# A change to a kernel

A Trainium2 kernel in raw Bass. Each change is traced through the code before it is run; then its result is given, and at the end why.

## The inputs

From the reference program:

~~~python
D_MODEL = 1024
BATCH = 1
SEQ = 256
DEPTH = 1
LRU_W = 256
LRU_BLOCKS = 4
LRU_BLOCK_W = LRU_W // LRU_BLOCKS
LRU_C = 8.0
CONV_W = 4
MLSTM_HEADS = 4
MLSTM_HEAD_DIM = 64
MLSTM_W = MLSTM_HEADS * MLSTM_HEAD_DIM
MLSTM_CHUNK = 64
SB_HEADS = 4
SB_HEAD_DIM = 64
SB_W = SB_HEADS * SB_HEAD_DIM
SB_BLOCK = 128
FF = ((8 * D_MODEL // 3 + 255) // 256) * 256
EPS = 1e-6
SPLIT_SIZES = (LRU_W, LRU_W, 2 * MLSTM_W, MLSTM_W, MLSTM_W, MLSTM_HEADS, MLSTM_HEADS,
               SB_W, SB_W, SB_W, D_MODEL, D_MODEL, D_MODEL)
IN_COLS = sum(SPLIT_SIZES)
MIX_WIDTH = D_MODEL
HEAD_DIM = 64
A_WIDTH = D_MODEL // 4
B_WIDTH = D_MODEL // 2
C_WIDTH = D_MODEL // 4
A_HEADS = A_WIDTH // HEAD_DIM
B_HEADS = B_WIDTH // HEAD_DIM
C_GROUPS = C_WIDTH // HEAD_DIM
IN_COLS_2 = 2 * A_WIDTH + 3 * B_WIDTH + 2 * C_WIDTH
CHUNK = 128
MOBA_BLOCK = 256
MOBA_TOPK = 3
Q_BLK = 64
CONV_WIDTH = 31
MEM_LEN = 256
X_HEADS = 4
X_HEAD_DIM = D_MODEL // X_HEADS
D_FF = 4 * D_MODEL
def setup_inputs(seed=0):
    out = dict(first_inputs(seed))
    for name, value in second_inputs(seed + 1).items():
        if name != "x":
            out[name + "_2"] = value
    return out
def setup_inputs(seed=0):
    import zlib
    import numpy as np
    out = dict(_drawn_inputs(seed))
    spreads = {}
    factors = {'norm_mix_g': 3.277,
     'lru_ba': 8.0,
     'lru_bx': 8.0,
     'mlstm_ig_b': 8.0,
     'norm_ffn_g': 3.388,
     'gate_ln_g_2': 3.015,
     'gate_ln_b_2': 7.552,
     'b_s_2': 5.675,
     'b_dw_2': 2.877,
     'conv_gn_b_2': 5.012}
    for name, (base, spread) in spreads.items():
        noise = np.random.default_rng([zlib.crc32(name.encode()), seed]).standard_normal(out[name].shape)
        drawn = base * np.exp(spread * noise) if base else spread * noise
        out[name] = __import__('jax').numpy.asarray(drawn.astype(out[name].dtype))
    for name, factor in factors.items():
        out[name] = (out[name] * factor).astype(out[name].dtype)
    return out
~~~

## The kernel

This version passes the check below. Parts that the changes do not touch are left out, as marked.

~~~python
from contextlib import ExitStack
import math
import concourse.bass as bass
from concourse import mybir
P = 128
T = 256
TT = T // P
D = 1024
KD = D // P
F1 = 2816
F2 = 4096
NB = 512
EPS = 1e-6
RAW = 3
SPLIT = 3
ARENA = 17466
LEAD = 2
# ... lines 18 to 24 left out
VEC_A = [("norm_mix_g", 8), ("norm_ffn_g", 8), ("pre_mix_g_2", 8), ("mem_g_2", 8), ("pre_x_g_2", 8),
         ("pre_ffn_g_2", 8), ("lru_ba", 2), ("lru_bx", 2), ("lru_lambda", 2), ("conv_lru_w", 8),
         ("conv_mlstm_w", 16), ("b_dw_2", 2), ("conv_gn_g_2", 2), ("conv_gn_b_2", 2), ("b_s_2", 4)]
VEC_OFF = {}
_n = 0
for _name, _rows in VEC_A:
    VEC_OFF[_name] = _n
    _n += _rows
VEC_ROWS = _n
DW_TAPS = 31
DW_ROWS = 2 * DW_TAPS
# ... lines 36 to 83 left out
class Semaphores:
    def __init__(self, new):
        self.act_h = new("act_h")
        self.act_hl = new("act_hl")
        self.act_step = new("act_step")
        self.bias_in = new("bias_in")
# ... lines 90 to 93 left out
        self.dist = new("dist")
# ... lines 95 to 100 stand in the diff
        self.gn_sd = new("gn_sd")
        self.gn_sq = new("gn_sq")
# ... lines 103 to 110 left out
        self.ident = new("ident")
# ... lines 112 to 125 left out
        self.lru_in = new("lru_in")
# ... lines 127 to 141 left out
        self.m_yb = new("m_yb")
# ... lines 143 to 148 stand in the diff
        self.mo_o = new("mo_o")
# ... lines 150 to 154 left out
        self.pool_step = new("pool_step")
# ... lines 156 to 174 left out
        self.vec_in = new("vec_in")
        self.vec_out = new("vec_out")
        self.vec_turned = new("vec_turned")
# ... lines 178 to 180 left out
        self.w_used = new("w_used")
# ... lines 182 to 199 left out
        self.y_a = new("y_a")
        self.y_b = new("y_b")
        self.y_c = new("y_c")
# ... lines 203 to 207 left out
def two_blocks(nc, w, out):
    groups, chunks = plan_weights(w)
    n_groups = len(groups)
    ctx = ExitStack()
# ... lines 212 to 217 stand in the diff
        act_h = sb("act_h", [P, KD, T], F32R)
        act_l = sb("act_l", [P, KD, T], F32R)
        hid_h = [sb(f"hid_h{i}", [P, 4, T], F32R) for i in range(2)]
        hid_l = [sb(f"hid_l{i}", [P, 4, T], F32R) for i in range(2)]
        hid1_h = [sb(f"hid1_h{i}", [P, 2, T], F32R) for i in range(2)]
        hid1_l = [sb(f"hid1_l{i}", [P, 2, T], F32R) for i in range(2)]
        x = sb("x", [P, TT, D])
        xn = sb("xn", [P, TT, D])
        diag = sb("diag", [P, TT, P])
        row_g = sb("row_g", [P, D])
        vec_rows = sb("vec_rows", [P, P])
        dw_rows = sb("dw_rows", [P, P])
        vec = sb("vec", [P, VEC_ROWS])
        dw = sb("dw", [P, DW_ROWS])
        ident = sb("ident", [P, P])
        block_mean = sb("block_mean", [P, P])
        if_bias = sb("if_bias", [4, 2])
        neg_half = sb("neg_half", [P, 4])
# ... lines 236 to 241 left out
        arena = sb("arena", [P, ARENA])
        top = [0]
        def carve(*shape):
# ... lines 245 to 251 left out
                a = a.rearrange("p (a b c) -> p a b c", a=shape[0], b=shape[1])
# ... lines 253 to 258 stand in the diff
        s_k = carve(2, T)
        s_v = carve(TT, T)
# ... lines 261 to 271 left out
        era = top[0]
# ... lines 273 to 277 left out
        top1 = top[0]
        top[0] = era
        sb_a = carve(4, DIAG)
        top[0] = max(top[0], top1)
# ... lines 282 to 287 stand in the diff
        h_val = carve(2 * T)
        top[0] = 0
# ... lines 290 to 308 left out
        top[0] = attn
        post_junk = carve(TT, D)
        top[0] = attn
# ... lines 312 to 314 left out
        bank = [ctx.enter_context(nc.psum_tensor(f"bank{i}", [P, NB], F32)) for i in range(8)]
        sem = Semaphores(lambda name: ctx.enter_context(nc.semaphore(name)))
# ... lines 317 to 319 left out
        def low_sem(g):
            return sem.low_by_pool if g % 2 else sem.low_by_dve
        def before(g):
            return g // 2 + 1
        def part(tiles, g):
            _, view, nk, width = groups[g]
            return tiles[g % len(tiles)][:, :].rearrange("p (k n) -> p k n", n=view)[:, 0:nk, 0:width]
        def split_of(kt, is_mem):
# ... lines 328 to 341 stand in the diff
        X_READY_END = 4 + 4 + 2 + 3 * TT
# ... lines 343 to 345 left out
        class Count:
            def __init__(self):
                self.steps, self.counts, self.used, self.pairs = 0, {}, 0, 0
            def seen(self, name, n=1):
                self.counts[name] = self.counts.get(name, 0) + n
                return self.counts[name]
            def step(self):
                self.steps += 1
                return self.steps
# ... lines 355 to 357 left out
            def groups_of(self, key, mode):
                for g, kts in chunks[key]:
                    yield g, kts
                    self.used += 1
# ... lines 362 to 368 stand in the diff
                for src, row, n, d, c, cw in dmas:
                    sp.dma_start(tile[:, 0:n, d:d + cw],
                                 src[row:row + n * P, c:c + cw].rearrange("(k p) n -> p k n", p=P))\
                      .then_inc(raw_in[g % RAW], 16)
            for t in range(TT):
                sp.wait_ge(sem.x_ready, X_READY_END - TT + 1 + t)
                sp.dma_start(out[t * P:(t + 1) * P, :], x[:, t, :]).then_inc(sem.stored, 16)
            sp.wait_ge(sem.stored, 16 * TT)
        @block.gpsimd
        def _(pool):
            me = Count()
            split = [0]
            def split_low(upto):
                while split[0] < min(upto, n_groups):
                    g = split[0]
                    split[0] += 1
                    if g % 2 == 0:
                        continue
                    pool.wait_ge(sem.w_high, g + 1)
                    if g >= SPLIT:
                        pool.wait_ge(sem.w_used, g - SPLIT + 1)
                    pool.tensor_tensor(part(low, g), part(raw, g), f32(part(high, g)), ALU.subtract)\
                        .then_inc(sem.low_by_pool, 1)
            def rsqrt(k, t, halves):
                v = var[:, 2 * k + t:2 * k + t + 1]
                if halves:
                    pool.tensor_scalar(v, sums[:, t, 0:1], sums[:, t, 1:2], EPS, ALU.add, ALU.add)\
                        .then_inc(sem.pool_step, 1)
                else:
                    pool.tensor_scalar(v, sums[:, t, 0:1], EPS, None, ALU.add).then_inc(sem.pool_step, 1)
                pool.wait_ge(sem.pool_step, me.step())
                pool.tensor_tensor(rstd[:, 2 * k + t:2 * k + t + 1], v, neg_half[:, 0:1], ALU.pow)\
                    .then_inc(sem.rstd, 1)
            def setup():
                pool.memset(ident[:, :], 0.0).then_inc(sem.pool_step, 1)
# ... lines 404 to 418 stand in the diff
                                   pattern=[[-1, P]], channel_multiplier=1).then_inc(sem.consts, 1)
                pool.memset(neg_one, -1.0).then_inc(sem.consts, 1)
                pool.memset(head_row[0:4], 0.0).then_inc(sem.pool_step, 1)
                pool.wait_ge(sem.pool_step, me.step())
                pool.affine_select(out=head_row[0:4], in_=head_row[0:4], compare_op=ALU.not_equal, fill=1.0, base=0,
                                   pattern=[[-1, 4], [0, P]], channel_multiplier=1).then_inc(sem.consts, 1)
                pool.memset(block_mean[:, :], 0.0).then_inc(sem.pool_step, 1)
                pool.wait_ge(sem.pool_step, me.step())
# ... lines 427 to 430 left out
            def norm(n):
                for t in range(TT):
                    pool.wait_ge(sem.sumsq, me.seen("sumsq", {FINAL: 2, 1: 3 - 2 * t}.get(n, 1)))
                    rsqrt(n, t, n in (FINAL, 1))
# ... lines 435 to 446 left out
            def block2_masks():
# ... lines 448 to 455 left out
                pool.wait_ge(sem.pool_step, me.step())
# ... lines 457 to 460 left out
            def ln_rstd():
                pool.wait_ge(sem.ln_stat, me.seen("ln_stat", 2))
                v = tiny[:, 17:20:2]
# ... lines 464 to 469 stand in the diff
                    rsqrt(POST + i, t, True)
            def ahead_of(key, mode):
                for g, _ in me.groups_of(key, mode):
# ... lines 473 to 478 stand in the diff
            ahead_of("vo", "T")
            ahead_of("sqk", "C")
            mlstm_cols()
            ahead_of(("gate", 0), "T")
# ... lines 483 to 487 left out
            norm(3)
            ahead_of(("gate", 4), "T")
# ... lines 490 to 495 stand in the diff
            n1 = F1 // 256
# ... lines 497 to 534 left out
        def _(act):
            me = Count()
            split = [0]
            def f(dst, src, func, **k):
                return act.activation(dst, src, func, **k)
            def split_high(upto):
                while split[0] < min(upto, n_groups):
                    g = split[0]
                    split[0] += 1
                    act.wait_ge(raw_in[g % RAW], arrived(g))
                    if g >= SPLIT:
                        act.wait_ge(sem.w_used, g - SPLIT + 1)
                    f(part(high, g), part(raw, g), ACT.Copy).then_inc(sem.w_high, 1)
# ... lines 548 to 567 stand in the diff
                f(tiny[:, 0:2], lam, ACT.Abs).then_inc(sem.act_step, 1)
                act.wait_ge(sem.act_step, me.step())
                f(tiny[:, 2:4], tiny[:, 0:2], ACT.Exp, scale=-1.0).then_inc(sem.lam_e, 1)
            def square(src, t, c, junk, done):
                f(junk, src, ACT.Square, scale=1 / math.sqrt(D), accum_out=sums[:, t, c:c + 1]).then_inc(done, 1)
            def norm_stat(n):
                if n in (1, FINAL):
                    me.seen("tile0_used")
                if n == 1:
                    for c in range(2):
                        for t in range(TT):
                            act.wait_ge(sem.x_ready, me.seen("x_ready"))
                            cut = slice(c * NB, (c + 1) * NB)
                            square(x[:, t, cut], t, c, xn[:, t, cut], sem.sumsq)
                elif n == FINAL:
                    for t in range(TT):
                        for c in range(2):
                            act.wait_ge(sem.x_ready, me.seen("x_ready"))
                            cut = slice(c * NB, (c + 1) * NB)
# ... lines 587 to 605 left out
            def norm_split(n):
                if n != 3:
                    act.wait_ge(sem.w_used, me.used)
                for q in range(4):
                    act.wait_ge(sem.turned, me.seen("turned"))
                    for k in range(2):
                        kt = 2 * q + k
                        ins = f(split_of(kt, n == 3)[0], bank[4 + q][:, k * T:(k + 1) * T], ACT.Copy,
                                scale=col(NORM_GAIN[n], kt))
                    ins.then_inc(sem.act_h, 1)
            def norm(n):
                norm_stat(n)
                norm_split(n)
# ... lines 619 to 669 left out
            def lru_scan():
                act.wait_ge(sem.lru_gelu, me.seen("lru_gelu"))
                f(xa, xa, ACT.Tanh, scale=SQRT_2_PI).then_inc(sem.lru_tg, 1)
# ... lines 673 to 689 left out
            def sb_scores():
# ... lines 691 to 696 left out
                f(flat(sb_a), flat(sb_a), ACT.Exp, scale=-1.0).then_inc(sem.act_step, 1)
                act.wait_ge(sem.act_step, me.step())
                f(flat(sb_a), flat(sb_a), ACT.Ln, bias=1.0).then_inc(sem.sb_ln, 1)
# ... lines 700 to 702 left out
                    f(sb_a[:, h, :], bank[4 + h][:, 0:DIAG], ACT.Exp).then_inc(sem.sb_a, 1)
# ... lines 704 to 715 stand in the diff
                    act.wait_ge(sem.turned, me.seen("turned"))
                    f(flat(act_h[:, 2 * q:2 * q + 2, :]), bank[4 + q][:, :], ACT.Copy, scale=0.5)\
                        .then_inc(sem.act_h, 1)
            def hidden1(c):
                act.wait_ge(sem.w_used, me.used)
                b0, _ = me.pair()
                f(h_act, b0[:, :], ACT.Tanh, scale=0.5).then_inc(sem.hid_t, 1)
                act.wait_ge(sem.hid_a, me.seen("hid_a", 1))
                f(flat(hidden_of(c, True)[0]), h_val, ACT.Copy).then_inc(sem.hid_h, 1)
            def hidden2(c):
                act.wait_ge(sem.w_used, me.used)
                for b in range(2):
                    src = me.pair()[b]
# ... lines 729 to 759 left out
            def moba_turned():
# ... lines 761 to 769 stand in the diff
                act.wait_ge(sem.gn_y, me.seen("gn_y"))
                f(flat(act_h[:, 6:8, :]), cx, ACT.Copy, scale=0.5).then_inc(sem.act_h, 1)
            def post_in(c):
                for t, b in enumerate(me.pair()):
                    if c == 1 and t == 0:
                        act.wait_ge(sem.tile0_used, me.seen("tile0_used"))
                    else:
                        act.wait_ge(sem.w_used, me.used)
# ... lines 778 to 797 left out
            def x_out():
                act.wait_ge(sem.w_used, me.used)
                for q in range(4):
                    act.wait_ge(sem.x_o, me.seen("x_o"))
                    f(flat(act_h[:, 2 * q:2 * q + 2, :]), bank[4 + q][:, :], ACT.Copy).then_inc(sem.act_h, 1)
            def ahead_of(key, mode):
                for g, _ in me.groups_of(key, mode):
                    split_high(g + LEAD + 1)
            def ahead_of_half(key, i):
                split_high(chunks[key][i][0] + LEAD + 1)
# ... lines 808 to 817 stand in the diff
            ifsv_in()
# ... lines 819 to 826 left out
            ahead_of(("gate", 0), "T")
# ... lines 828 to 849 stand in the diff
            for c in range(2):
                ahead_of(("wo", c), "T")
            norm(1)
# ... lines 853 to 885 left out
            ahead_of_half(("kv", 3), 0)
# ... lines 887 to 897 stand in the diff
                post_in(c)
            norm(4)
# ... lines 900 to 917 left out
        def _(dve):
            me = Count()
            split = [0]
            stt, ts, tt = dve.scalar_tensor_tensor, dve.tensor_scalar, dve.tensor_tensor
            MUL, ADD, SUB, MAX, MIN = ALU.mult, ALU.add, ALU.subtract, ALU.max, ALU.min
            def split_low(upto):
                while split[0] < min(upto, n_groups):
                    g = split[0]
                    split[0] += 1
                    if g % 2:
                        continue
                    dve.wait_ge(sem.w_high, g + 1)
                    if g >= SPLIT:
                        dve.wait_ge(sem.w_used, g - SPLIT + 1)
                    tt(part(low, g), part(raw, g), f32(part(high, g)), SUB).then_inc(sem.low_by_dve, 1)
            def setup():
                dve.memset(lru_x[:, :, 0:3], 0.0)
                dve.memset(m_x[:, :, 0:3], 0.0)
# ... lines 936 to 942 stand in the diff
                ts(s_, e, 2.0, None, ADD).then_inc(sem.dve_step, 1)
# ... lines 944 to 946 left out
                tt(s_, s_, e, MUL).then_inc(sem.dve_step, 1)
                dve.wait_ge(sem.dve_step, me.step())
                tt(p_, s_, s_, MUL).then_inc(sem.dve_step, 1)
# ... lines 950 to 965 left out
            def norm_diag(n):
                for t in range(TT):
                    dve.wait_ge(sem.rstd, me.seen("rstd"))
                    ts(diag[:, t, :], ident[:, :], rstd[:, 2 * n + t:2 * n + t + 1], None, MUL).then_inc(sem.diag, 1)
            def norm_split(n):
                for q in range(4):
                    dve.wait_ge(sem.act_h, me.seen("act_h"))
                    for k in range(2):
                        kt = 2 * q + k
                        h_, l_ = split_of(kt, n == 3)
                        ins = stt(l_, bank[4 + q][:, k * T:(k + 1) * T], col(NORM_GAIN[n], kt), f32(h_), MUL, SUB)
                    ins.then_inc(sem.act_hl, 1)
            def norm(n):
                norm_diag(n)
                norm_split(n)
# ... lines 981 to 986 left out
            def conv(dst, src, taps, weight, tiles, first, done=None, tile_of=lambda dst, c: dst[:, c, :]):
                for j in taps:
                    for c in range(tiles):
# ... lines 990 to 994 left out
                        if c == tiles - 1 or (done and j == taps[-1]):
                            if done and j == taps[-1]:
                                ins.then_inc(done, 1)
                            else:
                                ins.then_inc(sem.dve_step, 1)
# ... lines 1000 to 1005 stand in the diff
                dve.wait_ge(sem.bias_in, me.seen("bias_in", 32))
                ts(rows[0:4, 0, :], bank[6][0:4, T:2 * T], if_bias[:, 1:2], None, ADD)
                ts(rows[0:4, 1, :], bank[6][0:4, 0:T], if_bias[:, 0:1], None, ADD).then_inc(sem.if_rows, 1)
                dve.wait_ge(sem.log_f, me.seen("log_f"))
                r = [rows[0:4, i, :] for i in range(6)]
                stt(r[0], r[0], 0.0, r[2], MIN, SUB).then_inc(sem.dve_step, 1)
# ... lines 1012 to 1052 left out
            def lru_scan():
# ... lines 1054 to 1071 left out
                tt(xa, xa, lru_g, MUL).then_inc(sem.lru_gelu, 1)
                dve.wait_ge(sem.lru_tg, me.seen("lru_tg"))
                stt(lru_g, xa, 1.0, lru_g, ADD, MUL).then_inc(sem.dve_step, 1)
                dve.wait_ge(sem.dve_step, me.step())
                stt(y[:, 0:2, :], lru_g, 0.5, l_s, MUL, MUL).then_inc(sem.y_a, 1)
            def sb_scores():
# ... lines 1078 to 1100 stand in the diff
                    f32(flat(act_h[:, 2 * q:2 * q + 2, :])), MUL, SUB).then_inc(sem.act_hl, 1)
# ... lines 1102 to 1196 left out
            def conv_dw(first, end):
                conv(cv, glu, range(first, end), lambda j, c: dw[:, 2 * j + c:2 * j + c + 1], 2, 0)
            def conv_bias():
                for c in range(2):
                    ts(cv[:, c, :], cv[:, c, :], 0.5, col("b_dw_2", c), MUL, ADD).then_inc(sem.conv_done, 1)
                dve.wait_ge(sem.conv_done, me.seen("conv_done", 2))
            def group_mean():
                dve.wait_ge(sem.gn_mean, me.seen("gn_mean"))
                tt(cx, flat(cv), bank[6][:, :], SUB).then_inc(sem.dve_step, 1)
                dve.wait_ge(sem.dve_step, me.step())
                tt(cs, cx, cx, MUL).then_inc(sem.gn_sq, 1)
            def group_norm():
                dve.wait_ge(sem.gn_sd, me.seen("gn_sd"))
                dve.reciprocal(cs, cs).then_inc(sem.dve_step, 1)
                dve.wait_ge(sem.dve_step, me.step())
                tt(cx, cx, cs, MUL).then_inc(sem.dve_step, 1)
                dve.wait_ge(sem.dve_step, me.step())
                for c in range(2):
                    a = cx[:, c * T:(c + 1) * T]
                    ts(a, a, col("conv_gn_g_2", c), col("conv_gn_b_2", c), MUL, ADD).then_inc(sem.gn_z, 1)
                dve.wait_ge(sem.gn_t, me.seen("gn_t"))
                stt(cx, cs, 1.0, cx, ADD, MUL).then_inc(sem.gn_y, 1)
            def group_norm_low():
                dve.wait_ge(sem.act_h, me.seen("act_h"))
                stt(flat(act_l[:, 6:8, :]), cx, 0.5, f32(flat(act_h[:, 6:8, :])), MUL, SUB).then_inc(sem.act_hl, 1)
            def gain(b, t, c):
# ... lines 1223 to 1225 left out
                cut = slice(c * NB, (c + 1) * NB)
# ... lines 1227 to 1256 left out
            def ahead_of(key, mode):
# ... lines 1258 to 1267 stand in the diff
            ahead_of("vo", "T")
# ... lines 1269 to 1271 left out
            ahead_of(("gate", 0), "T")
# ... lines 1273 to 1286 stand in the diff
            turn_merged()
# ... lines 1288 to 1308 left out
            conv_dw(8, 17)
            ahead_of("za", "T")
            moba_scores(0)
# ... lines 1312 to 1333 stand in the diff
            group_norm_low()
# ... lines 1335 to 1357 left out
        def _(pe):
# ... lines 1359 to 1361 left out
            def mm3(dst, lhs_h, lhs_l, rhs_h, rhs_l, start, stop):
                mm(dst, lhs_l, rhs_h, start, False)
                mm(dst, lhs_h, rhs_l, False, False)
                return mm(dst, lhs_h, rhs_h, False, stop)
            def products(key, mode, c=0, width=NB, fresh=False, tile0=False, first=True, last=True, kt0=0, is_mem=False):
                parity = me.pairs % 2
                ids = chunks[key]
                n_kt = sum(len(kts) for _, kts in ids)
                for g, kts in me.groups_of(key, mode):
                    pe.wait_ge(low_sem(g), before(g))
                    wh, wl = part(high, g), part(low, g)
                    by_tile = tile0 and kts[-1] == n_kt - 1
                    order = [(j, kt, t) for j, kt in enumerate(kts) for t in range(TT)]
                    if by_tile:
                        order = [(j, kt, t) for t in range(TT) for j, kt in enumerate(kts)]
                    for j, kt, t in order:
                        s0, s1 = kt == 0 and first, kt == n_kt - 1 and last
                        tok = slice(t * P, (t + 1) * P)
                        if fresh and t == 0 and kt % 2 == 0:
                            pe.wait_ge(sem.act_hl, me.seen("act_hl"))
# ... lines 1382 to 1388 stand in the diff
                        elif mode == "C":
                            for i in (2 * t, 2 * t + 1):
                                ch = slice(i * P, (i + 1) * P)
# ... lines 1392 to 1401 stand in the diff
                                          wh[:, j, n * NB:(n + 1) * NB], wl[:, j, n * NB:(n + 1) * NB], s0, s1)
# ... lines 1403 to 1420 stand in the diff
                            ins = turn(bank[4 + q][:, k * T + t * P:k * T + (t + 1) * P], xn[:, t, kt * P:(kt + 1) * P])
                    ins.then_inc(sem.turned, 1)
            def norm(src=x):
                for t in range(TT):
                    pe.wait_ge(sem.diag, me.seen("diag"))
                    for kt in range(KD):
                        o = (kt % 2) * T + t * P
                        ins = mm(bank[4 + kt // 2][:, o:o + P], src[:, t, kt * P:(kt + 1) * P], diag[:, t, :])
                        if t == 1 and kt % 2:
                            ins.then_inc(sem.turned, 1)
# ... lines 1431 to 1485 left out
                pe.wait_ge(sem.y_b, me.seen("y_b"))
# ... lines 1487 to 1502 left out
            def sb_out():
                pe.wait_ge(sem.sb_a_masked, me.seen("sb_a_masked", 2))
                pe.wait_ge(sem.sb_a, me.seen("sb_a", 4))
                for h in (0, 1, 2, 3):
# ... lines 1507 to 1513 stand in the diff
                pe.wait_ge(sem.ws_masked, me.seen("ws_masked"))
                for h in range(4):
                    ins = turn(bank[7][:, h * P:(h + 1) * P], spatial_w[:, h, :])
# ... lines 1517 to 1527 left out
            def moba_turn(i):
                if i == 0:
                    pe.wait_ge(sem.mo_sc, me.seen("mo_sc", 4))
# ... lines 1531 to 1536 stand in the diff
                        ins = turn(bank[4 + h][:, k * P:(k + 1) * P], sc[:, 4 * i + h, k * P:(k + 1) * P])
# ... lines 1538 to 1549 left out
            def group_mean():
# ... lines 1551 to 1557 stand in the diff
                for h in range(4):
# ... lines 1559 to 1570 left out
            def x_out():
                pe.wait_ge(sem.x_t, me.seen("x_t", 4))
                for h in range(4):
                    for c in range(2):
                        for m in range(2):
                            ch = slice((2 * h + c) * P, (2 * h + c + 1) * P)
# ... lines 1577 to 1585 stand in the diff
            if_rows()
            pe.wait_ge(sem.qk_in, 2)
            products("vo", "T")
# ... lines 1589 to 1602 left out
            pe.wait_ge(sem.gate_in, 4)
            products(("gate", 3), "T")
            sb_sums()
            pe.wait_ge(sem.gate_in, 6)
# ... lines 1607 to 1622 stand in the diff
                products(("wo", c), "T", fresh=c == 0, tile0=c == 1)
            norm()
# ... lines 1625 to 1649 left out
            products(("kv", 1), "C", is_mem=True)
            pe.wait_ge(sem.v2_in, 2)
# ... lines 1652 to 1669 stand in the diff
                products(("mix_bottom", c), "T", kt0=4, fresh=c == 0, tile0=c == 1, first=False)
            norm()
# ... lines 1672 to 1711 left out
~~~

## The check

Each version is built for the chip and then run in the instruction-level simulator with its race detector on. The run must end, and the outputs must be finite and agree with the reference within bounds. A version can fail by a data race, a semaphore race, a deadlock, NaN or inf, wrong values, a read of memory that it has not written, or a refusal by the build. The simulator fills memory that was never written with NaN and refuses most reads of bytes that still belong to an earlier tile.

## Change 1, to the kernel above

~~~diff
--- before.py
+++ after.py
@@ -95,6 +95,8 @@
         self.dve_step = new("dve_step")
         self.dw_in = new("dw_in")
         self.exp_m = new("exp_m")
+        self.gain_in = new("gain_in")
+        self.gain_turned = new("gain_turned")
         self.gate_in = new("gate_in")
         self.gate_w = new("gate_w")
         self.gn_mean = new("gn_mean")
@@ -143,6 +145,8 @@
         self.mem_in = new("mem_in")
         self.merge = new("merge")
         self.merged = new("merged")
+        self.merged_1 = new("merged_1")
+        self.half_used = new("half_used")
         self.mixed = new("mixed")
         self.mo_max = new("mo_max")
         self.mo_n = new("mo_n")
@@ -212,6 +216,8 @@
     with ctx:
         def sb(name, shape, dt=F32):
             return ctx.enter_context(nc.sbuf_tensor(name, shape, dt))
+        def flat(ap):
+            return ap.rearrange("p a b -> p (a b)")
         raw = [sb(f"raw{s}", [P, GROUP]) for s in range(RAW)]
         high = [sb(f"high{s}", [P, GROUP], F32R) for s in range(SPLIT)]
         low = [sb(f"low{s}", [P, GROUP], F32R) for s in range(SPLIT)]
@@ -253,6 +259,7 @@
             return a
         y = carve(6, T)
         gates = carve(TT, 3 * D)
+        SHARE = top[0]
         m_v = carve(TT, 4, 65)
         m_o = carve(TT, T)
         s_q = carve(2, T)
@@ -282,6 +289,8 @@
         l_r, l_i, l_u, l_a = (gates[:, :, 2 * D + i * T:2 * D + (i + 1) * T] for i in range(4))
         l_s, xa = (gates[:, :, D + NB + i * T:D + NB + (i + 1) * T] for i in range(2))
         mem = arena[:, MEM:MEM + TT * D].rearrange("p (t d) -> p t d", t=TT)
+        share_1 = [arena[:, SHARE + i * NB:SHARE + (i + 1) * NB] for i in range(4)]
+        share_2 = [flat(s_v)] + [arena[:, era + i * NB:era + (i + 1) * NB] for i in range(3)]
         top[0] = 0
         h_act = carve(2 * T)
         h_tmp = carve(2 * T)
@@ -328,14 +337,14 @@
             if is_mem:
                 return hid_h[kt // 4][:, kt % 4, :], hid_l[kt // 4][:, kt % 4, :]
             return act_h[:, kt, :], act_l[:, kt, :]
+        def branch_of(b):
+            return (hid1_h[b], hid1_l[b]) if b < 2 else (act_h[:, 4:6, :], act_l[:, 4:6, :])
         def hidden_of(c, first_ffn):
             return (hid1_h[c % 2], hid1_l[c % 2]) if first_ffn else (hid_h[c % 2], hid_l[c % 2])
         def col(name, i=0):
             return vec[:, VEC_OFF[name] + i:VEC_OFF[name] + i + 1]
         def f32(ap):
             return ap.bitcast(F32)
-        def flat(ap):
-            return ap.rearrange("p a b -> p (a b)")
         def in2(ap):
             return ap.rearrange("p (a b) -> p a b", a=2)
         NORM_GAIN = ["norm_mix_g", "norm_ffn_g", "pre_mix_g_2", "mem_g_2", "pre_x_g_2", "pre_ffn_g_2"]
@@ -362,7 +371,15 @@
                 self.pairs += {"W": 2, "F": 0}.get(mode, 1)
         @block.sync
         def _(sp):
+            sp.dma_start(vec_rows[0:KD, :], w["norm_mix_g"].rearrange("(r c) -> r c", c=P)).then_inc(sem.gain_in, 16)
             for g, (dmas, view, nk, width) in enumerate(groups):
+                if g == RAW:
+                    for name, n in VEC_A[1:]:
+                        sp.dma_start(vec_rows[VEC_OFF[name]:VEC_OFF[name] + n, :], w[name].rearrange("(r c) -> r c", c=P))\
+                          .then_inc(sem.vec_in, 16)
+                    sp.dma_start(dw_rows[0:DW_ROWS, :], w["w_dw_2"].rearrange("(r c) -> r c", c=P)).then_inc(sem.dw_in, 16)
+                    for i, name in enumerate(("mlstm_ig_b", "mlstm_fg_b")):
+                        sp.dma_start(if_bias[:, i:i + 1], w[name].rearrange("(a b) -> a b", b=1)).then_inc(sem.bias_in, 16)
                 if g >= RAW:
                     sp.wait_ge(low_sem(g - RAW), before(g - RAW))
                 tile = part(raw, g)
@@ -404,15 +421,16 @@
                 pool.wait_ge(sem.pool_step, me.step())
                 pool.affine_select(out=ident[:, :], in_=ident[:, :], compare_op=ALU.not_equal, fill=1.0, base=0,
                                    pattern=[[-1, P]], channel_multiplier=1).then_inc(sem.ident, 1)
+                pool.memset(neg_half[:, :], -0.5).then_inc(sem.pool_step, 1)
+                pool.wait_ge(sem.pool_step, me.step())
+            def constants():
                 pool.memset(gate_w[0], 0.0)
-                pool.memset(neg_half[:, :], -0.5)
                 pool.memset(gate_w[1], 0.0).then_inc(sem.pool_step, 1)
                 pool.wait_ge(sem.pool_step, me.step())
                 for i, name in enumerate(("lru_wa", "lru_wx")):
                     for g in range(4):
                         q = 64 * (g % 2)
                         pool.dma_start(gate_w[i][q:q + 64, g // 2, q:q + 64], w[name][g]).then_inc(sem.gate_w, 16)
-                split_low(LEAD)
                 pool.memset(neg_tri, -1.0).then_inc(sem.pool_step, 1)
                 pool.wait_ge(sem.pool_step, me.step())
                 pool.affine_select(out=neg_tri, in_=neg_tri, compare_op=ALU.is_ge, fill=0.0, base=0,
@@ -464,6 +482,12 @@
                 pool.tensor_scalar(v, v, EPS, None, ALU.add).then_inc(sem.pool_step, 1)
                 pool.wait_ge(sem.pool_step, me.step())
                 pool.tensor_tensor(rstd[:, 24:26], v, neg_half[:, 0:2], ALU.pow).then_inc(sem.ln_rstd, 1)
+            def merge_1():
+                for c in range(2):
+                    for t in range(TT):
+                        pool.wait_ge(sem.merge, 4 + 2 * c + t + 1)
+                        m = xn[:, t, c * NB:(c + 1) * NB]
+                        pool.tensor_tensor(m, m, share_1[2 * c + t], ALU.add).then_inc(sem.merged_1, 1)
             def post_norm(i):
                 for t in range(TT):
                     pool.wait_ge(sem.post_sum, me.seen("post_sum", 2 if i == 2 else 3 - 2 * t))
@@ -473,6 +497,8 @@
                     split_low(g + LEAD + 1)
             setup()
             norm(0)
+            split_low(LEAD)
+            constants()
             ahead_of("lru", "C")
             ahead_of("qk", "C")
             ahead_of("ifsv", "T")
@@ -490,6 +516,8 @@
             ahead_of(("gate", 5), "T")
             for b in range(3):
                 ahead_of(("branch", b), "W")
+                if b == 1:
+                    merge_1()
             for c in range(2):
                 ahead_of(("wo", c), "T")
             norm(1)
@@ -548,20 +576,17 @@
             def setup():
                 act.dma_start(x[:, 0, :], w["x"][0:P, :]).then_inc(sem.x_in, 16)
                 act.dma_start(x[:, 1, :], w["x"][P:T, :]).then_inc(sem.x1_in, 16)
-                for name, n in VEC_A:
-                    act.dma_start(vec_rows[VEC_OFF[name]:VEC_OFF[name] + n, :], w[name].rearrange("(r c) -> r c", c=P))\
-                       .then_inc(sem.vec_in, 16)
-                act.dma_start(dw_rows[0:DW_ROWS, :], w["w_dw_2"].rearrange("(r c) -> r c", c=P))\
-                   .then_inc(sem.dw_in, 16)
-                for i, name in enumerate(("mlstm_ig_b", "mlstm_fg_b")):
-                    act.dma_start(if_bias[:, i:i + 1], w[name].rearrange("(a b) -> a b", b=1)).then_inc(sem.bias_in, 16)
                 load_row("final_norm_g")
-                split_high(LEAD)
+                split_high(1)
             def load_row(name):
                 act.dma_start(row_g[:, :], w[name].partition_broadcast(P)).then_inc(sem.row_in, 16)
+            def gain_0():
+                act.wait_ge(sem.gain_turned, 1)
+                f(vec[:, 0:KD], bank[4][:, 0:KD], ACT.Copy).then_inc(sem.vec_out, 1)
+                act.wait_ge(sem.vec_out, me.seen("vec_out"))
             def vectors():
                 act.wait_ge(sem.vec_turned, me.seen("vec_turned", 2))
-                f(vec[:, :], bank[4][:, 0:VEC_ROWS], ACT.Copy).then_inc(sem.vec_out, 1)
+                f(vec[:, KD:VEC_ROWS], bank[4][:, KD:VEC_ROWS], ACT.Copy).then_inc(sem.vec_out, 1)
                 f(dw[:, :], bank[4][:, P:P + DW_ROWS], ACT.Copy).then_inc(sem.vec_out, 1)
                 act.wait_ge(sem.vec_out, me.seen("vec_out", 2))
                 lam = vec[:, VEC_OFF["lru_lambda"]:VEC_OFF["lru_lambda"] + 2]
@@ -704,12 +729,11 @@
             def sb_out():
                 act.wait_ge(sem.sb_o, me.seen("sb_o"))
                 f(flat(y[:, 4:6, :]), bank[4][:, :], ACT.Copy).then_inc(sem.y_c, 1)
-            def split_y():
-                act.wait_ge(sem.y_a, 1)
-                act.wait_ge(sem.y_b, 1)
-                act.wait_ge(sem.y_c, 1)
-                act.wait_ge(sem.w_used, me.used)
-                f(flat(act_h[:, 0:6, :]), flat(y[:, 0:6, :]), ACT.Copy).then_inc(sem.act_h, 1)
+            def high_of_branch(b):
+                act.wait_ge((sem.y_a, sem.y_b, sem.y_c)[b], 1)
+                if b == 2:
+                    act.wait_ge(sem.w_used, me.used)
+                f(flat(branch_of(b)[0]), flat(y[:, 2 * b:2 * b + 2, :]), ACT.Copy).then_inc(sem.act_h, 1)
             def turn_merged():
                 act.wait_ge(sem.w_used, me.used)
                 for q in range(4):
@@ -761,9 +785,10 @@
                 for h in range(4):
                     act.wait_ge(sem.mo_turned, me.seen("mo_turned"))
                     f(pt[:, h, :], bank[4 + h][:, 0:DIAG], ACT.Copy).then_inc(sem.mo_t, 1)
-            def group_norm():
+            def group_sd():
                 act.wait_ge(sem.gn_var, me.seen("gn_var"))
                 f(cs, bank[7][:, :], ACT.Sqrt, bias=EPS).then_inc(sem.gn_sd, 1)
+            def group_tanh():
                 act.wait_ge(sem.gn_z, me.seen("gn_z", 2))
                 f(cs, cx, ACT.Tanh, scale=0.5).then_inc(sem.gn_t, 1)
             def group_norm_high():
@@ -808,10 +833,13 @@
                 me.used += 1
                 me.pairs += i
             setup()
-            vectors()
-            norm(0)
+            gain_0()
+            norm_stat(0)
+            split_high(LEAD)
+            norm_split(0)
             ahead_of("lru", "C")
             copy_pair(lru_x[:, :, 3:], lru_g, sem.lru_in)
+            vectors()
             ahead_of("qk", "C")
             copy_pair(m_x[:, 0:2, 3:], m_x[:, 2:4, 3:], sem.qk_in)
             ahead_of("ifsv", "T")
@@ -828,22 +856,24 @@
             gate_in(0)
             ahead_of(("gate", 1), "T")
             gate_in(1)
-            lru_scan()
             ahead_of(("gate", 2), "T")
             gate_in(2)
             mlstm_turn()
+            lru_scan()
             sb_scores()
             ahead_of(("gate", 3), "T")
             gate_in(3)
             sb_sums()
             norm_stat(3)
+            for b in range(2):
+                high_of_branch(b)
             ahead_of(("gate", 4), "T")
             gate_in(4)
             norm_split(3)
             sb_out()
             ahead_of(("gate", 5), "T")
             gate_in(5)
-            split_y()
+            high_of_branch(2)
             for b in range(3):
                 ahead_of(("branch", b), "W")
             turn_merged()
@@ -887,11 +917,12 @@
             moba_turned()
             ahead_of_half(("kv", 3), 1)
             kv_in(3)
+            group_sd()
             high_of_bank(0, bank[5], sem.ya2_turned)
             high_of_bank(2, bank[4], sem.mo_o)
             for c in range(2):
                 ahead_of(("mix_top", c), "T")
-            group_norm()
+            group_tanh()
             group_norm_high()
             for c in range(2):
                 ahead_of(("mix_bottom", c), "T")
@@ -936,7 +967,6 @@
                 dve.memset(m_v[:, :, :, 64:65], 1.0)
                 dve.memset(ones4[0:4], 1.0).then_inc(sem.dve_step, 1)
                 dve.wait_ge(sem.dve_step, me.step())
-                split_low(LEAD)
             def vectors():
                 dve.wait_ge(sem.lam_e, me.seen("lam_e"))
                 e, s_, p_, q_ = tiny[:, 2:4], tiny[:, 4:6], tiny[:, 6:8], tiny[:, 14:16]
@@ -1000,6 +1030,7 @@
                                 dve.wait_ge(sem.dve_step, me.step())
             def lru_conv():
                 dve.wait_ge(sem.lru_in, me.seen("lru_in", 2))
+                dve.wait_ge(sem.vec_out, 3)
                 conv(xa, lru_x, range(4), lambda j, c: col("conv_lru_w", 2 * j + c), 2, 0, sem.lru_conv)
             def if_rows():
                 dve.wait_ge(sem.if_turned, me.seen("if_turned"))
@@ -1078,23 +1109,27 @@
                 dve.wait_ge(sem.sb_ln, me.seen("sb_ln"))
                 for h in range(4):
                     stt(sb_a[:, h, :], bank[4 + h][:, 0:DIAG], 0.0, sb_a[:, h, :], MAX, ADD).then_inc(sem.sb_sp, 1)
-            def split_y():
+            def low_of_branch(b):
                 dve.wait_ge(sem.act_h, me.seen("act_h"))
-                tt(flat(act_l[:, 0:6, :]), flat(y[:, 0:6, :]), f32(flat(act_h[:, 0:6, :])), SUB).then_inc(sem.act_hl, 1)
+                h_, l_ = branch_of(b)
+                tt(flat(l_), flat(y[:, 2 * b:2 * b + 2, :]), f32(flat(h_)), SUB).then_inc(sem.act_hl, 1)
             def merge(b):
-                dve.wait_ge(sem.w_used, me.used)
                 for c in range(2):
+                    if c == 0:
+                        dve.wait_ge(sem.half_used, me.seen("half_used"))
+                    else:
+                        dve.wait_ge(sem.w_used, me.used)
                     for t in range(TT):
                         src = me.pair(1 - c)[t]
                         g = gates[:, t, b * D + c * NB:b * D + (c + 1) * NB]
-                        m = xn[:, t, c * NB:(c + 1) * NB]
-                        if b == 0:
-                            stt(m, g, 1.0, src[:, :], ADD, MUL).then_inc(sem.merge, 1)
-                        else:
-                            tmp = (h_act, h_tmp)[t]
-                            stt(tmp, g, 1.0, src[:, :], ADD, MUL).then_inc(sem.merge, 1)
-                            dve.wait_ge(sem.merge, 4 * b + 2 * c + t + 1)
-                            tt(m, m, tmp, ADD).then_inc(sem.merged, 1)
+                        share = (xn[:, t, c * NB:(c + 1) * NB], share_1[2 * c + t], share_2[2 * c + t])[b]
+                        stt(share, g, 1.0, src[:, :], ADD, MUL).then_inc(sem.merge, 1)
+                    if b == 2:
+                        for t in range(TT):
+                            m = xn[:, t, c * NB:(c + 1) * NB]
+                            dve.wait_ge(sem.merge, 8 + 2 * c + t + 1)
+                            dve.wait_ge(sem.merged_1, 2 * c + t + 1)
+                            tt(m, m, share_2[2 * c + t], ADD).then_inc(sem.merged, 1)
             def low_of_bank(q, scale=1.0, b=None):
                 dve.wait_ge(sem.act_h, me.seen("act_h"))
                 stt(flat(act_l[:, 2 * q:2 * q + 2, :]), (b or bank[4 + q])[:, :], scale,
@@ -1258,10 +1293,12 @@
                 for g, _ in me.groups_of(key, mode):
                     split_low(g + LEAD + 1)
             setup()
-            vectors()
-            norm(0)
+            norm_diag(0)
+            split_low(LEAD)
+            norm_split(0)
             ahead_of("lru", "C")
             lru_conv()
+            vectors()
             ahead_of("qk", "C")
             ahead_of("ifsv", "T")
             if_rows()
@@ -1273,14 +1310,16 @@
             mlstm_scores()
             ahead_of(("gate", 1), "T")
             mlstm_out()
+            ahead_of(("gate", 2), "T")
             lru_scan()
-            ahead_of(("gate", 2), "T")
             sb_scores()
             ahead_of(("gate", 3), "T")
+            for b in range(2):
+                low_of_branch(b)
             ahead_of(("gate", 4), "T")
             norm(3)
             ahead_of(("gate", 5), "T")
-            split_y()
+            low_of_branch(2)
             for b in range(3):
                 ahead_of(("branch", b), "W")
                 merge(b)
@@ -1312,22 +1351,22 @@
             conv_dw(17, 20)
             moba_norm(0)
             ahead_of("v2", "T")
+            conv_dw(20, 24)
             za_in()
             moba_scores(1)
             ln_apply()
+            conv_dw(24, 28)
             ahead_of(("kv", 1), "C")
+            conv_dw(28, DW_TAPS)
+            conv_bias()
             moba_norm(1)
-            conv_dw(20, 25)
             ahead_of(("kv", 2), "T")
             low_of_bank(1, b=bank[4])
+            group_mean()
             spatial()
-            conv_dw(25, 29)
             ahead_of(("kv", 3), "T")
-            conv_dw(29, DW_TAPS)
-            conv_bias()
             low_of_bank(0, b=bank[5])
             low_of_bank(2, b=bank[4])
-            group_mean()
             for c in range(2):
                 ahead_of(("mix_top", c), "T")
             group_norm()
@@ -1382,7 +1421,7 @@
                         if mode == "F":
                             in_h, in_l = (half[:, kt, :] for half in hidden_of(c, key[0] == "down1"))
                         else:
-                            in_h, in_l = split_of(2 * c + kt if mode == "W" else kt0 + kt, is_mem)
+                            in_h, in_l = split_of(kt0 + kt, is_mem)
                         if mode == "T":
                             ins = mm3(bank[2 * parity + t][:, 0:width], in_h[:, tok], in_l[:, tok],
                                       wh[:, j, 0:width], wl[:, j, 0:width], s0, s1)
@@ -1392,10 +1431,6 @@
                                 o = (i % 2) * T
                                 ins = mm3(bank[2 * parity + i // 2][:, o:o + T], wh[:, j, ch], wl[:, j, ch],
                                           in_h, in_l, s0 and o == 0, s1)
-                        elif mode == "W":
-                            for n in range(2):
-                                ins = mm3(bank[2 * ((parity + n) % 2) + t][:, :], in_h[:, tok], in_l[:, tok],
-                                          wh[:, j, n * NB:(n + 1) * NB], wl[:, j, n * NB:(n + 1) * NB], s0, s1)
                         else:
                             for n in range(2):
                                 ins = mm3(bank[4 + 2 * t + n][:, :], in_h[:, tok], in_l[:, tok],
@@ -1403,18 +1438,42 @@
                         if by_tile and t == 0 and s1:
                             ins.then_inc(sem.tile0_used, 1)
                     ins.then_inc(sem.w_used, 1)
+            def branch_products(b):
+                parity = me.pairs % 2
+                for g, kts in me.groups_of(("branch", b), "W"):
+                    pe.wait_ge(low_sem(g), before(g))
+                    wh, wl = part(high, g), part(low, g)
+                    for n in range(2):
+                        if b:
+                            pe.wait_ge(sem.merge, 4 * (b - 1) + 2 * n + 2)
+                        elif n:
+                            pe.wait_ge(sem.gate_in, 12)
+                        cut = slice(n * NB, (n + 1) * NB)
+                        for t in range(TT):
+                            tok = slice(t * P, (t + 1) * P)
+                            for kt in kts:
+                                in_h, in_l = branch_of(b)
+                                ins = mm3(bank[2 * ((parity + n) % 2) + t][:, :], in_h[:, kt, tok], in_l[:, kt, tok],
+                                          wh[:, kt, cut], wl[:, kt, cut], kt == 0, kt == kts[-1])
+                        ins.then_inc((sem.half_used, sem.w_used)[n], 1)
             def turn(dst, src):
                 n = src.shape[0]
                 return pe.transpose(dst, src, ident[0:n, 0:n])
+            def gain_0():
+                pe.wait_ge(sem.ident, me.seen("ident"))
+                pe.wait_ge(sem.gain_in, 16)
+                turn(bank[4][:, 0:KD], vec_rows[0:KD, :]).then_inc(sem.gain_turned, 1)
+                pe.wait_ge(sem.vec_out, me.seen("vec_out"))
             def vectors():
-                pe.wait_ge(sem.ident, me.seen("ident"))
-                pe.wait_ge(sem.vec_in, me.seen("vec_in", 16 * len(VEC_A)))
+                pe.wait_ge(sem.vec_in, 16 * (len(VEC_A) - 1))
                 turn(bank[4][:, 0:VEC_ROWS], vec_rows[0:VEC_ROWS, :]).then_inc(sem.vec_turned, 1)
                 pe.wait_ge(sem.dw_in, me.seen("dw_in", 16))
                 turn(bank[4][:, P:P + DW_ROWS], dw_rows[0:DW_ROWS, :]).then_inc(sem.vec_turned, 1)
                 pe.wait_ge(sem.vec_out, me.seen("vec_out", 2))
             def turn_x():
                 for q in range(4):
+                    if q % 2 == 0:
+                        pe.wait_ge(sem.merged, me.seen("merged", 2))
                     for k in range(2):
                         for t in range(TT):
                             kt = 2 * q + k
@@ -1507,7 +1566,6 @@
                     ins = weighted(bank[4][:, (h // 2) * T:(h // 2 + 1) * T], s_v, sb_a, h, h, h < 2)
                 ins.then_inc(sem.sb_o, 1)
             def turn_merged():
-                pe.wait_ge(sem.merged, me.seen("merged", 8))
                 pe.wait_ge(sem.y_c, 1)
                 turn_x()
             def spatial_w_turn():
@@ -1531,6 +1589,7 @@
                 else:
                     pe.wait_ge(sem.act_hl, me.seen("act_hl"))
                     pe.wait_ge(sem.ya2_tok, me.seen("ya2_tok", 2))
+                    pe.wait_ge(sem.gn_sq, me.seen("gn_sq"))
                 for h in range(4):
                     pe.wait_ge(sem.mo_n, me.seen("mo_n"))
                     for k in range(3):
@@ -1551,7 +1610,6 @@
                 pe.wait_ge(sem.conv_done, me.seen("conv_done", 2))
                 mm(bank[6][:, :], block_mean[:, :], flat(cv)).then_inc(sem.gn_mean, 1)
             def group_var():
-                pe.wait_ge(sem.gn_sq, me.seen("gn_sq"))
                 mm(bank[7][:, :], block_mean[:, :], cs).then_inc(sem.gn_var, 1)
             def x_scores():
                 pe.wait_ge(sem.xq_in, 4)
@@ -1577,9 +1635,10 @@
                             ins = mm(bank[4 + h][:, c * T:(c + 1) * T], v_mem[:, m, ch], x_pt[:, h, m, :],
                                      start=m == 0, stop=m == 1)
                     ins.then_inc(sem.x_o, 1)
-            vectors()
+            gain_0()
             norm()
             products("lru", "C", fresh=True)
+            vectors()
             products("qk", "C")
             pe.wait_ge(sem.lru_in, 2)
             products("ifsv", "T", width=264)
@@ -1607,16 +1666,14 @@
             products(("gate", 4), "T")
             pe.wait_ge(sem.sb_a, 4)
             norm(mem)
-            pe.wait_ge(sem.act_hl, me.seen("act_hl", 4))
+            pe.wait_ge(sem.act_hl, me.seen("act_hl", 3))
             sb_out()
             pe.wait_ge(sem.gate_in, 8)
             products(("gate", 5), "T")
-            pe.wait_ge(sem.act_hl, me.seen("act_hl"))
             for b in range(3):
-                pe.wait_ge(sem.gate_in, 12)
-                if b:
-                    pe.wait_ge(sem.merge, 4 * b)
-                products(("branch", b), "W", b)
+                if b == 2:
+                    pe.wait_ge(sem.act_hl, me.seen("act_hl", 4))
+                branch_products(b)
             turn_merged()
             pe.wait_ge(sem.merge, 12)
             for c in range(2):
@@ -1652,18 +1709,18 @@
             pe.wait_ge(sem.mo_t, me.seen("mo_t", 4))
             moba_values(0)
             spatial()
+            group_mean()
             products(("kv", 2), "T", is_mem=True)
             moba_turn(1)
             pe.wait_ge(sem.kv_in, 4)
             products(("kv", 3), "T", is_mem=True)
             pe.wait_ge(sem.mo_t, me.seen("mo_t", 4))
+            group_var()
             turn_256(bank[5], vn).then_inc(sem.ya2_turned, 1)
             moba_values(1)
-            group_mean()
             pe.wait_ge(sem.act_hl, me.seen("act_hl"))
             pe.wait_ge(sem.kv_in, 6)
             products(("mix_top", 0), "T", last=False)
-            group_var()
             pe.wait_ge(sem.kv_in, 8)
             products(("mix_top", 1), "T", last=False)
             for c in range(2):
~~~

### Trace

1. The hunks, in order.
- New semaphores `gain_in`, `gain_turned`, `merged_1`, `half_used`. `flat` moves up. `SHARE` marks the arena after `gates`; `share_1` is 4×512 from there, `share_2` is `s_v` plus 3×512 at `era`.
- `branch_of` puts branches 0 and 1 in hid1 and branch 2 in act[4:6].
- SP loads `norm_mix_g` first and the other vectors at `g == RAW`.
- Pool splits `setup` from `constants` and gains `merge_1`.
- ACT gains `gain_0`, a later `vectors`, `high_of_branch`, `group_sd` and `group_tanh`; its `lru_scan` moves after `mlstm_turn`.
- DVE gets a later `vectors`, `low_of_branch` and a new `merge`; `lru_scan` moves after `ahead_of(("gate", 2))`, and the conv taps and group mean move earlier.
- PE gains `gain_0` and `branch_products`, merged waits in `turn_x`, and earlier `group_mean` and `group_var`.

2. Start-up. PE waits ident and `gain_in` 16, then turns rows 0:8 into bank 4. ACT copies `vec[:, 0:8]` and `vec_out` is 1; PE waits 1 before `norm` writes bank 4. Does DVE see `ident` before `norm_diag(0)`? PE(ident) → `gain_turned` → ACT `norm_stat(0)` → sumsq → Pool → rstd → DVE orders it. `neg_half` has its own `pool_step` wait before the pow.

3. Late vectors. VEC_ROWS is 80; `vec_in` gets 14·16, and PE waits 16·(15−1). Rows 8..79 are disjoint from the early transpose. Bank 4 was last read by norm 0, and the four `act_hl` waits inside the fresh lru products cover that. `vec_out` reaches 3 for ACT, PE and `lru_conv`. The DMAs at `g == RAW` precede any wait in SP. No cycle.

4. First splits. ACT splits g=0 in setup and g=1 after `norm_stat(0)`. DVE takes g=0 after `norm_diag`; Pool takes g=1 after `norm(0)`. Pool's norm needs only sumsq. These all advance.

5. Counts around `sb_out`. `act_hl` is 4 (norm 0), 6 (branches 0 and 1), 10 (norm 3), 11 (branch 2). PE waits 4+3 = 7, which is quarter 0 of norm 3, bank 4, the bank `sb_out` writes. Before branch 2 it waits 11, which frees banks 5–7. Branch 0 with n=0 has no `gate_in` 10 wait. Is gate 4's bank pair free? ACT runs `gate_in(4)` before `norm_split(3)`, and `act_hl` 7 needs that split's first `act_h`, so yes. For n=1 the code waits `gate_in` 12.

6. Branches. Three raw, three high and three low tiles beside a 69,864-byte arena, with two 1024-wide k tiles per branch, fit GROUP = 2048. A branch is then one group and a gate is two. `merge` waits for b=1 are 2 then 4; for b=2, 6 then 8. DVE waits `half_used` b+1 for c=0 and `w_used` for c=1. For b=2, c=1, t=1 it waits merge 12 and `merged_1` 4. Pool's `merge_1` reads SBUF only, after merge 5..8. `merged` reaches 4, and `turn_x` waits 2 and then 4, with kt 0..3 being c=0.

7. Share storage. `m_v` 520 + `m_o` 512 + `s_q` 512 + `s_k` 512 = 2056, so `share_1` (2048) stops short of `s_v`. `share_2` lies on `s_v` and `sb_a`, last read by PE in `sb_out`, before the branches in PE order. Whether `mem` or a mask overlaps cannot be told from the printed carves.

8. Group norm. Taps run 17–20, 20–24, 24–28, 28–31 with no gap. PE `group_mean` waits `conv_done` and writes bank 6. `moba_turn(1)` rewrites banks 4–7 after `gn_sq`, which follows DVE's read of bank 6. `group_var` writes bank 7 after four `mo_t`. DVE `spatial` follows DVE `group_mean`, and PE issued `spatial` before `group_mean`, so that chain moves. The bank of `spatial` and the place of `cs` are left out.

9. The moved `lru_scan`. `l_s, xa` are `gates[:, :, D + NB + i*T ...]`, columns 1536..2047. `merge` reads gate 2b+c at `b*D + c*NB`, so these are gate 3's columns, which `gate_in(3)` fills. What keeps ACT's `gate_in(3)` behind DVE's last reads, `stt(lru_g, xa, 1.0, ...)` and `stt(y[:, 0:2, :], lru_g, 0.5, l_s, ...)`?

10. Before the change: let gate 2's groups be G and G+1, gate 3's G+2 and G+3. `ahead_of(("gate", 1))` reaches split bound G+2, so it stops at G+1. The DVE half of gate 3 was split in `ahead_of(("gate", 2))`, after `lru_scan`. PE gate 3 waits `low_sem`, and ACT `gate_in(3)` follows PE. That was a complete chain.

11. After: `ahead_of(("gate", 2))` runs with bound (G+1)+3 = G+4, so DVE splits its half of gate 3, G+2, before it enters `lru_scan`, and Pool's half, G+3, does not wait for the scan. Their `w_used` waits need only PE through group G. PE may finish gate 3 while DVE is still in the scan. ACT's own split for `ahead_of(("gate", 3))` reaches G+5, whose raw slot needs low of G+2, also early. The weight path no longer orders the pair.

12. Other orders. ACT `lru_scan` waits `lru_gelu`, runs Tanh on xa and increments `lru_tg`. DVE's two reads come after `lru_tg`. ACT goes on to `sb_scores`, whose printed lines wait only `act_step`, and then `gate_in(3)`. DVE increments `y_a` at the end, but the first printed ACT wait on `y_a` is in `high_of_branch(0)`, after `gate_in(3)`. PE waits `y_b`, not `y_a`, near `sb_scores`. The ACT Exp and Ln over `sb_a` are long beside two 512-element DVE operations, which is timing and not an order. ACT lines 691–696 and PE lines 1589–1602 are left out and could hold a wait.

13. Columns 2D.. (`l_r` to `l_a`) belong to gates 4 and 5. Gate 4's groups are split at `ahead_of(("gate", 3))`, after `lru_scan`, so those stay ordered.

14. Weighing: start-up, the branch counts, the shares and group norm close on printed waits, apart from unseen carves. The open place is ACT's write of gate 3 over `xa` and `l_s`, against DVE reads that only the former split position held back. No printed wait replaces it. The forecast is a data race there, with real doubt because an unseen wait in `sb_scores` would close it.

Verdict before the run: it fails with a data race (chance of passing: 42 in 100).

### Result

The version passed the check.

## Why change 1 passed

A near version failed with a data race:

~~~text
RaceCondition: Single-core race (core 0)
READ(vec) without proper synchronization with prior op WRITE(vec) which is Activation instruction #21, but this READ is only synchronized with Activation instructions through #20.
Prior Instruction I-715 : ACT Activation wait:S[vec_turned]>=2 out=[dt.float32@vec_set+8:[[88, 128], [1, 80]]] in=[dt.float32@bank4_set+8:[[512, 128], [1, 80]], 0, 1, 0] func=ActivationFunctionType.Copy  update:S[vec_out]++1
[cut]
~~~

From that version to this one:

~~~diff
--- before.py
+++ after.py
@@ -1031,4 +1031,5 @@
             def lru_conv():
                 dve.wait_ge(sem.lru_in, me.seen("lru_in", 2))
+                dve.wait_ge(sem.vec_out, 3)
                 conv(xa, lru_x, range(4), lambda j, c: col("conv_lru_w", 2 * j + c), 2, 0, sem.lru_conv)
             def if_rows():
~~~

The easiest place to break is the first DVE read of the late part of `vec`. The change puts ACT's `vectors()` after the copies that increment `lru_in`. In `lru_conv`, `dve.wait_ge(sem.lru_in, me.seen("lru_in", 2))` therefore orders DVE only behind those copies. It says nothing about the later write `f(vec[:, KD:VEC_ROWS], bank[4][:, KD:VEC_ROWS], ACT.Copy)`, yet `conv` reads `col("conv_lru_w", 2 * j + c)` from that range.

The near version lacks `dve.wait_ge(sem.vec_out, 3)`. Its message names a WRITE(vec) by Activation #21, at `vec_set+8`, 80 columns wide, while the READ is synchronized only through #20. That is this copy. The reading instruction is cut, and the taps of `lru_conv` are likely.

With the line, 3 is `gain_0`'s increment plus the `vec` and `dw` copies, all ACT's, so both tables are complete before the taps. The old order was safe because DVE ran `vectors()`, with its wait on `lam_e`, before `lru_conv`. The rule comes from the message, and the page "Trainium Architecture — The Big Picture" of the Trainium skill agrees: unsynchronised access by two engines to the same memory is a hazard.

On a chip. No chip run of this version is shown, and a pass in the simulator leaves that open.

The trace in hindsight. Step 3 passed over the deciding line in half a sentence, "`vec_out` reaches 3 for ACT, PE and `lru_conv`". It never showed that `lru_in` alone stops before the new `vec` write, so the riskiest new read went unnamed in step 14. It also miscounted: the row counts in `VEC_A` sum to 88, not 80, and the late rows are 8 to 87. The message's stride of 88 and width of 80 confirm this.

Steps 9 to 12 found no printed order between DVE's last reads of `xa` and `l_s` and `gate_in(3)`, and step 14 turned that gap into the forecast. The passing run reported no such race. The line that orders the pair is not printed, and the suspicion should have stayed open at lower weight.

Step 6 took GROUP as 2048, which is not printed.

To carry over. When a producer's writes move behind the semaphore increment that its consumer waits on, check every later reader of that buffer for a wait that counts the moved write. Here a wait on `lru_in` no longer implied that `vec` was complete.
